# A change to a kernel

A Trainium2 kernel in Tile. Each change is traced through the code before it is run; then its result is given, and at the end why.

## The inputs

From the reference program:

~~~python
D_MODEL = 1024
BATCH = 1
SEQ = 512
DEPTH = 2
CTX_LEN = 256
GRID_W = 64
EPS = 1e-6
A_WIDTH = D_MODEL // 4
A_HEADS = 4
A_HEAD_DIM = A_WIDTH // A_HEADS
CHUNK = 128
B_WIDTH = D_MODEL // 2
B_HEADS = 4
B_V_DIM = B_WIDTH // B_HEADS
B_QK_DIM = B_V_DIM // 2
ROPE_AXIS_DIM = B_QK_DIM // 2
ROPE_THETA = 10000.0
Q_BLOCK = 128
C_WIDTH = D_MODEL // 4
C_CONV = 31
MIX_WIDTH = A_WIDTH + B_WIDTH + C_WIDTH
QK_COLS = B_HEADS * 2 * B_QK_DIM
COL_A = 0
COL_Q = COL_A + 2 * A_WIDTH
COL_K = COL_Q + QK_COLS
COL_V = COL_K + QK_COLS
COL_C = COL_V + B_WIDTH
IN_COLS = COL_C + 2 * C_WIDTH
D_FF = ((8 * D_MODEL // 3 + 127) // 128) * 128
FFN_CONV = 3
kernel_name = "hybrid_diff_gmlp_conformer_dit"
F32 = jnp.float32
_drawn_inputs = setup_inputs
def setup_inputs(seed: int = 0) -> dict:
    key = jax.random.key(seed)
    ks = jax.random.split(key, 30)
    L = DEPTH
    def nrm(i, shape, s):
        return jax.random.normal(ks[i], shape, F32) * s
    return {
        "x": nrm(0, (BATCH, SEQ, D_MODEL), 1.0),
        "c": nrm(1, (BATCH, D_MODEL), 1.0),
        "ctx": nrm(2, (BATCH, CTX_LEN, D_MODEL), 1.0),
        "c_ctx": nrm(3, (D_MODEL,), 1.0),
        "w_mod": nrm(4, (L, D_MODEL, 6 * D_MODEL), D_MODEL ** -0.5),
        "b_mod": nrm(5, (L, 6 * D_MODEL), 0.02),
        "norm1_g": 1.0 + nrm(6, (L, D_MODEL), 0.05),
        "w_in": nrm(7, (L, D_MODEL, IN_COLS), D_MODEL ** -0.5),
        "ln_v_g": 1.0 + nrm(8, (L, A_WIDTH), 0.05),
        "ln_v_b": nrm(9, (L, A_WIDTH), 0.02),
        "w_s": nrm(10, (L, A_HEADS, CHUNK, CHUNK), CHUNK ** -0.5),
        "b_s": nrm(11, (L, A_HEADS, CHUNK), 0.02),
        "q_norm_g": 1.0 + nrm(12, (L, B_QK_DIM), 0.05),
        "k_norm_g": 1.0 + nrm(13, (L, B_QK_DIM), 0.05),
        "lam_q1": nrm(14, (L, B_QK_DIM), 0.1),
        "lam_k1": nrm(15, (L, B_QK_DIM), 0.1),
        "lam_q2": nrm(16, (L, B_QK_DIM), 0.1),
        "lam_k2": nrm(17, (L, B_QK_DIM), 0.1),
        "subln_g": 1.0 + nrm(18, (L, B_V_DIM), 0.05),
        "conv_w": nrm(19, (L, C_CONV, C_WIDTH), C_CONV ** -0.5),
        "conv_b": nrm(20, (L, C_WIDTH), 0.02),
        "ln_c_g": 1.0 + nrm(21, (L, C_WIDTH), 0.05),
        "ln_c_b": nrm(22, (L, C_WIDTH), 0.02),
        "w_out": nrm(23, (L, MIX_WIDTH, D_MODEL), MIX_WIDTH ** -0.5),
        "norm2_g": 1.0 + nrm(24, (L, D_MODEL), 0.05),
        "w_gate": nrm(25, (L, D_MODEL, D_FF), D_MODEL ** -0.5),
        "w_val": nrm(26, (L, D_MODEL, D_FF), D_MODEL ** -0.5),
        "ffn_conv_w": nrm(27, (L, FFN_CONV, D_FF), FFN_CONV ** -0.5),
        "ffn_conv_b": nrm(28, (L, D_FF), 0.02),
        "w_down": nrm(29, (L, D_FF, D_MODEL), D_FF ** -0.5),
    }
def setup_inputs(seed=0):
    import zlib
    import numpy as np
    out = dict(_drawn_inputs(seed))
    spreads = {}
    factors = {'ln_v_g': 3.47,
     'ln_v_b': 8.0,
     'b_s': 8.0,
     'q_norm_g': 6.689,
     'k_norm_g': 6.219,
     'subln_g': 2.737,
     'conv_b': 8.0,
     'ln_c_g': 4.409,
     'ln_c_b': 8.0,
     'ffn_conv_b': 5.245}
    for name, (base, spread) in spreads.items():
        noise = np.random.default_rng([zlib.crc32(name.encode()), seed]).standard_normal(out[name].shape)
        drawn = base * np.exp(spread * noise) if base else spread * noise
        out[name] = __import__('jax').numpy.asarray(drawn.astype(out[name].dtype))
    for name, factor in factors.items():
        out[name] = (out[name] * factor).astype(out[name].dtype)
    return out
~~~

## The kernel

This version passes the check below.

~~~python
import math
from contextlib import ExitStack
import numpy as np
import concourse.bass as bass
import concourse.tile as tile
from concourse import mybir
from concourse._compat import with_exitstack
F32 = mybir.dt.float32
F32R = mybir.dt.float32r
AF = mybir.ActivationFunctionType
ALU = mybir.AluOpType
AX = mybir.AxisListType
PSUM = bass.MemoryType.PSUM
P = 128
DM = 1024
KD = DM // P
LAT = 512
CTX = 256
TOK = LAT + CTX
DEPTH = 2
GRID_W = 64
EPS = 1e-6
HEADS = 4
QKD = 64
AW = 256
IN_COLS = 2560
COL_A, COL_Q, COL_K, COL_V, COL_C = 0, 512, 1024, 1536, 2048
CONV = 31
PAD = CONV // 2
DFF = 2816
NJ = DFF // P
NLT = LAT // P
NCT = CTX // P
CBUF = PAD + LAT + PAD + CTX + PAD
COUT = LAT + PAD + CTX
ROPE_THETA = 10000.0
NOSYNC = mybir.DependencyInfo(mybir.DependencyClass.NoSync, mybir.DependencyReason.DATA)
T_LNEXP, T_SIGM, T_GELU, T_SILU = 6, 2, 11, 18
CMODE = (0,)
CFIN = (-1, -1)
MDVE, MPE, MATT0, MATT1 = (4,), (2,), (), (3,)
CLOW = (4000, 4000)
HP = 600
RAWB = 2
SCP = 100
RLOW = 100
KXB = 4
FTB = 2
def lam_init_of(l):
    return 0.8 - 0.6 * math.exp(-0.3 * l)
@with_exitstack
def tile_backbone(
    ctx: ExitStack,
    tc: tile.TileContext,
    xin, cT, cvec, w_modN, w_modT, b_mod, norm1_g, norm2_g, w_in, w_out, w_gv, w_down,
    w_sT, b_s, lnv_gb, qk_g, lam_qk, subln_g, conv_w, conv_b, lnc_g, lnc_b,
    fconv_w, fconv_b, rope, eye, out,
):
    nc = tc.nc
    V, S, G, T = nc.vector, nc.scalar, nc.gpsimd, nc.tensor
    tab = {"load": None, "since": []}
    def table(set_id):
        ld = mybir.InstLoadActFuncSet(name=nc.get_next_instruction_name(), engine=mybir.EngineType.Activation,
                                      act_func_set_id=set_id, ins=[], outs=[])
        r = S.add_instruction(ld)
        for i in tab["since"]:
            tc.add_manual_dep(r.ins, i.name, NOSYNC, reason="activation table order")
        tab["load"], tab["since"] = r.ins, [r.ins]
    def act(out, in_, func, **kw):
        r = S.activation(out, in_, func, **kw)
        tab["since"].append(r.ins)
        tc.add_manual_dep(r.ins, tab["load"].name, NOSYNC, reason="activation table order")
        return r
    def low(n):
        return tc.high_priority(offset=-n)
    def sub_lo(o, a, hi, eng=None):
        (eng or V).tensor_sub(o, a, hi.bitcast(F32))
    def pool(stack, name, side, **kw):
        return stack.enter_context(tc.tile_pool(name=name, bufs=1, side=side, reuse_waits="tile", **kw))
    def psum_pool(stack, name):
        return stack.enter_context(tc.tile_pool(name=name, bufs=1, space=PSUM, reuse_waits="tile"))
    pers = pool(ctx, "pers", "left")
    wp = pool(ctx, "wp", "left")
    xT = pers.tile([P, KD, TOK], F32, name="xT")
    ident = pers.tile([P, P], F32, name="ident")
    ones = pers.tile([P, P], F32, name="ones")
    epsm = pers.tile([P, P], F32, name="epsm")
    epst = pers.tile([P, 1], F32, name="epst")
    cs = pers.tile([P, KD, 2], F32, name="cs")
    modv = pers.tile([P, DEPTH, 2, 6, KD], F32, name="modv")
    bmod = pers.tile([P, DEPTH, 6, KD], F32, name="bmod")
    ng = pers.tile([P, DEPTH, 2, KD], F32, name="ng")
    amod = pers.tile([P, DEPTH, 2, 2, KD], F32, name="amod")
    vecs = pers.tile([P, DEPTH, 2, 4], F32, name="vecs")
    cw = pers.tile([P, DEPTH, 2, CONV], F32, name="cw")
    fw = pers.tile([P, DEPTH, NJ, 3], F32, name="fw")
    fb = pers.tile([P, DEPTH, NJ], F32, name="fb")
    bst = pers.tile([P, DEPTH, HEADS], F32, name="bst")
    sublt = pers.tile([P, DEPTH], F32, name="sublt")
    nc.sync.dma_start(out=cs, in_=cT)
    nc.sync.dma_start(out=ident, in_=eye)
    for k in range(KD):
        nc.sync.dma_start(out=xT[:, k], in_=xin[:, k])
    nc.sync.dma_start(out=bmod, in_=b_mod)
    nc.sync.dma_start(out=ng[:, :, 0], in_=norm1_g)
    nc.sync.dma_start(out=ng[:, :, 1], in_=norm2_g)
    V.memset(ones, 1.0)
    V.memset(epsm, P * EPS)
    V.memset(epst, EPS)
    table(T_SILU)
    act(cs, cs, AF.Silu)
    def load_consts():
        nc.sync.dma_start(out=vecs[:, :, :, 0], in_=conv_b)
        nc.sync.dma_start(out=vecs[:, :, :, 1], in_=lnc_g)
        nc.sync.dma_start(out=vecs[:, :, :, 2], in_=lnc_b)
        nc.sync.dma_start(out=cw, in_=conv_w)
        nc.sync.dma_start(out=bst, in_=b_s)
        nc.sync.dma_start(out=sublt, in_=subln_g)
        nc.sync.dma_start(out=fw, in_=fconv_w)
        nc.sync.dma_start(out=fb, in_=fconv_b)
    def mod_rows(i, half, ps, tag, bufs, mrow, rp, rtag, rb, then=None):
        acc = ps.tile([2, 512], F32, tag=tag, name="mr", bufs=bufs)
        c0 = i * DM + half * 512
        for k2 in range(KD // 2):
            raw = rp.tile([P, 2, 512], F32, tag=rtag, name="mraw", bufs=rb)
            nc.sync.dma_start(out=raw, in_=w_modN[2 * k2 * P:(2 * k2 + 2) * P, c0:c0 + 512].rearrange(
                "(a p) n -> p a n", p=P))
            for a in range(2):
                k = 2 * k2 + a
                T.matmul(acc, cs[:, k], raw[:, a], start=k == 0, stop=k == KD - 1)
        if then:
            then()
        S.copy(mrow, acc)
        tr = ps.tile([P, 4, 2], F32, tag=tag, name="mt", bufs=bufs)
        for f in range(4):
            T.transpose(tr[:, f], mrow[:, f * P:(f + 1) * P], ident[:2, :2])
        f0 = 4 * half
        V.tensor_add(modv[:, 0, :, i, f0:f0 + 4], tr.rearrange("p f s -> p s f"),
                     bmod[:, 0, i, f0:f0 + 4].unsqueeze(1).to_broadcast([P, 2, 4]))
    def mod_dots(mp, csil, l, i, f, streams):
        w = mp.tile([P, DM], F32, tag="mraw", name="mraw", bufs=3)
        nc.sync.dma_start(out=w, in_=w_modT[MT[l, i], f])
        for s in streams:
            junk = w if s == streams[-1] else mp.tile([P, DM], F32, tag="junk", name="junk", bufs=1)
            V.tensor_tensor_reduce(
                out=junk, in0=w, in1=csil[:, s], scale=1.0, scalar=bmod[:, l, i, f:f + 1],
                op0=ALU.mult, op1=ALU.add, accum_out=modv[:, l, s, i, f:f + 1],
            )
    def mod_scale(l, n, f0, f1, streams):
        for s in streams:
            V.scalar_tensor_tensor(
                out=amod[:, l, s, n, f0:f1], in0=modv[:, l, s, 3 * n + 1, f0:f1], scalar=1.0,
                in1=ng[:, l, n, f0:f1], op0=ALU.add, op1=ALU.mult,
            )
    MT = {(0, 0): 0, (0, 3): 1, (0, 4): 2, (0, 5): 3}
    MT.update({(1, i): 4 + i for i in range(6)})
    lo_n = [0]
    def wload(src, shape):
        raw = wp.tile([P] + shape, F32, tag="raw", name="raw", bufs=RAWB)
        nc.sync.dma_start(out=raw, in_=src)
        return raw
    def wsplit(src, shape, eng="mix", raw=None):
        raw = raw or wload(src, shape)
        hi = wp.tile([P] + shape, F32R, tag="hi", name="whi", bufs=2)
        lo = wp.tile([P] + shape, F32R, tag="lo", name="wlo", bufs=2)
        lo_n[0] += 1
        with tc.high_priority(offset=400):
            S.copy(hi, raw)
            e = V if eng == "dve" else G if eng == "pool" or lo_n[0] % 2 else V
            sub_lo(lo, raw, hi, e)
        return hi, lo
    def mm3(o, lhi, llo, rhi, rlo, start, stop):
        T.matmul(o, lhi, rhi, start=start, stop=False)
        T.matmul(o, lhi, rlo, start=False, stop=False)
        T.matmul(o, llo, rhi, start=False, stop=stop)
    SEG = ((0, LAT), (LAT, TOK))
    class Norm:
        def __init__(self, np_):
            self.p = np_
            self.ss = np_.tile([P, TOK], F32, tag="nss", name="nss", bufs=1)
            self.rs = np_.tile([P, TOK], F32, tag="nrs", name="nrs", bufs=1)
        def add(self, k, s):
            a, b = SEG[s]
            if k == 0:
                S.activation(self.ss[:, a:b], xT[:, k, a:b], AF.Square)
            else:
                sq = self.p.tile([P, 512], F32, tag="nsq", name="nsq", bufs=2)
                S.activation(sq[:, :b - a], xT[:, k, a:b], AF.Square)
                V.tensor_add(self.ss[:, a:b], self.ss[:, a:b], sq[:, :b - a])
        def rstd(self, s, ps, tag, bufs):
            a, b = SEG[s]
            pm = ps.tile([P, 512], F32, tag=tag, name="nps", bufs=bufs)
            T.matmul(pm[:, :b - a], ones, self.ss[:, a:b], start=True, stop=True)
            act(self.rs[:, a:b], pm[:, :b - a], AF.Ln, bias=epst, scale=1.0 / DM)
            act(self.rs[:, a:b], self.rs[:, a:b], AF.Exp, scale=-0.5)
        def apply(self, l, n, s, k, hhi, hlo):
            a, b = SEG[s]
            t = self.p.tile([P, 512], F32, tag="nsq", name="nt", bufs=2)
            V.scalar_tensor_tensor(
                out=t[:, :b - a], in0=xT[:, k, a:b], scalar=amod[:, l, s, n, k:k + 1],
                in1=self.rs[:, a:b], op0=ALU.mult, op1=ALU.mult)
            sh = modv[:, l, s, 3 * n, k:k + 1]
            S.activation(hhi[:, k, a:b], t[:, :b - a], AF.Identity, bias=sh)
            V.scalar_tensor_tensor(
                out=hlo[:, k, a:b], in0=t[:, :b - a], scalar=sh,
                in1=hhi[:, k, a:b].bitcast(F32), op0=ALU.add, op1=ALU.subtract)
    nstack = ctx.enter_context(ExitStack())
    norm = None
    for l in range(DEPTH):
        last = l == DEPTH - 1
        NT_KV = NLT + NCT
        NT = NLT if last else NLT + NCT
        toks = LAT if last else TOK
        nseg = 1 if last else 2
        lam0 = lam_init_of(l)
        layer = ExitStack()
        mix = pool(layer, f"mix{l}", "right")
        yACh = mix.tile([P, 4, toks], F32R, name="yACh")
        yACl = mix.tile([P, 4, toks], F32R, name="yACl")
        nlam = mix.tile([P, 1], F32, name="nlam")
        sA = mix.tile([P, 2], F32, name="sA")
        hstack = ExitStack()
        hp = pool(hstack, f"h1_{l}", "right")
        hhi = hp.tile([P, KD, TOK], F32R, name="hhi")
        hlo = hp.tile([P, KD, TOK], F32R, name="hlo")
        cacc = mix.tile([P, 2, COUT], F32, name="cacc")
        cin = mix.tile([P, 2, CBUF], F32, name="cin")
        with ExitStack() as ph:
            sac = ExitStack()
            sp = pool(sac, f"s1_{l}", "left")
            ps = psum_pool(ph, f"ps1_{l}")
            def wsrc(col, k2):
                return w_in[l, 2 * k2 * P:(2 * k2 + 2) * P, col:col + 512].rearrange("(a p) n -> p a n", p=P)
            if l == 0:
                norm = Norm(sp)
                mrow = sp.tile([2, 512], F32, name="mrow")
                for k in range(KD):
                    norm.add(k, 0)
                    norm.add(k, 1)
                csil = sp.tile([P, 2, DM], F32, name="csil")
                mod_rows(1, 0, ps, "aux", 2, mrow, sp, "mraw", 3, lambda: nc.sync.dma_start(out=csil, in_=cvec))
                act(csil, csil, AF.Silu)
                table(T_LNEXP)
                for s in range(2):
                    norm.rstd(s, ps, "aux", 2)
                mod_scale(0, 0, 0, 4, (0, 1))
                pre = {}
                for half in range(2):
                    if half:
                        mod_rows(1, 1, ps, "aux", 2, mrow, sp, "mraw", 3)
                        mod_scale(0, 0, 4, 8, (0, 1))
                    for f in range(4 * half, 4 * half + 4):
                        mod_dots(sp, csil, 0, 0, f, (0, 1))
                        for s in range(2):
                            norm.apply(l, 0, s, f, hhi, hlo)
                        if f < 2:
                            pre[f] = wload(wsrc(COL_C, f), [2, 512])
                load_consts()
            else:
                table(T_LNEXP)
                pre = {}
                for s in range(2):
                    norm.rstd(s, ps, "aux", 2)
                for k in range(KD):
                    for s in range(2):
                        norm.apply(l, 0, s, k, hhi, hlo)
            lq = sp.tile([P, 4, QKD], F32, name="lq")
            nc.sync.dma_start(out=lq, in_=lam_qk[l])
            V.tensor_mul(lq[:, 0:2], lq[:, 0:2], lq[:, 2:4])
            V.tensor_reduce(out=sA, in_=lq[:, 0:2], op=ALU.add, axis=AX.X)
            act(sA, sA, AF.Exp)
            V.scalar_tensor_tensor(out=nlam, in0=sA[:, 1:2], scalar=-lam0, in1=sA[:, 0:1],
                                   op0=ALU.add, op1=ALU.subtract)
            G.memset(cin, 0.0)
            def proj_tok(col, tiles):
                pt = {t: ps.tile([P, 512], F32, tag="acc", name="acc", bufs=6) for t in tiles}
                for k2 in range(KD // 2):
                    wh, wl = wsplit(wsrc(col, k2), [2, 512])
                    for a in range(2):
                        k = 2 * k2 + a
                        for t in tiles:
                            sl = slice(t * P, (t + 1) * P)
                            T.matmul(pt[t], hhi[:, k, sl], wh[:, a], start=k == 0, stop=False)
                            T.matmul(pt[t], hhi[:, k, sl], wl[:, a], start=False, stop=False)
                            T.matmul(pt[t], hlo[:, k, sl], wh[:, a], start=False, stop=k == KD - 1)
                return pt
            pc = [[ps.tile([P, 512], F32, tag="acc" if s == 0 or m < 2 else "aux", name="accC",
                           bufs=6 if s == 0 or m < 2 else 2) for m in range(4)] for s in range(nseg)]
            for k2 in range(KD // 2):
                wh, wl = wsplit(wsrc(COL_C, k2), [2, 512], raw=pre.get(k2))
                for a in range(2):
                    k = 2 * k2 + a
                    for s in range(nseg):
                        t0, t1 = SEG[s]
                        for m in range(4):
                            ms = slice(m * P, (m + 1) * P)
                            mm3(pc[s][m][:, :t1 - t0], wh[:, a, ms], wl[:, a, ms], hhi[:, k, t0:t1], hlo[:, k, t0:t1],
                                k == 0, k == KD - 1)
            table(T_SIGM)
            for s in range(nseg):
                n = SEG[s][1] - SEG[s][0]
                o0 = PAD if s == 0 else 2 * PAD + LAT
                for c in range(2):
                    sg = sp.tile([P, 512], F32, tag="nsq", name="csg", bufs=2)
                    act(sg[:, :n], pc[s][2 + c][:, :n], AF.Sigmoid)
                    V.tensor_mul(cin[:, c, o0:o0 + n], pc[s][c][:, :n], sg[:, :n])
            if l == 0:
                with low(RLOW):
                    for i in MDVE:
                        for f in range(KD):
                            mod_dots(sp, csil, 0, i, f, (0, 1))
                    for i in MPE:
                        for half in range(2):
                            mod_rows(i, half, ps, "aux", 2, mrow, sp, "mraw", 3)
            pa = proj_tok(COL_A, range(NT))
            u = sp.tile([P, NT, AW], F32, name="u")
            v = sp.tile([P, NT, AW], F32, name="v")
            mv = sp.tile([P, NT, 2], F32, name="mv")
            lnv = sp.tile([P, 2, AW], F32, name="lnv")
            yA = sp.tile([P, NT, AW], F32, name="yA")
            nc.sync.dma_start(out=lnv, in_=lnv_gb[l])
            table(T_GELU)
            for t in range(NT):
                act(v[:, t], pa[t][:, AW:], AF.Gelu_apprx_tanh)
                act(u[:, t], pa[t][:, :AW], AF.Gelu_apprx_tanh)
            for t in range(NT):
                st6 = sp.tile([P, 6], F32, tag="st6", name="st6", bufs=2)
                V.bn_stats(out=st6, in_=v[:, t])
                V.bn_aggr(out=mv[:, t], in_=st6)
            rv = sp.tile([P, NT], F32, name="rv")
            nb = sp.tile([P, NT], F32, name="nb")
            table(T_LNEXP)
            act(rv, mv[:, :, 1], AF.Ln, bias=epst)
            act(rv, rv, AF.Exp, scale=-0.5)
            V.scalar_tensor_tensor(out=nb, in0=mv[:, :, 0], scalar=-1.0, in1=rv, op0=ALU.mult, op1=ALU.mult)
            vbh = sp.tile([P, NT, AW], F32R, name="vbh")
            vbl = sp.tile([P, NT, AW], F32R, name="vbl")
            for t in range(NT):
                S.activation(v[:, t], v[:, t], AF.Identity, bias=nb[:, t:t + 1], scale=rv[:, t:t + 1])
            G.tensor_mul(v, v, lnv[:, 0].unsqueeze(1).to_broadcast([P, NT, AW]))
            G.tensor_add(v, v, lnv[:, 1].unsqueeze(1).to_broadcast([P, NT, AW]))
            S.copy(vbh, v)
            sub_lo(vbl, v, vbh)
            wsh, wsl = wsplit(w_sT[l], [HEADS, P])
            for h in range(HEADS):
                pg = ps.tile([P, NT, 64], F32, tag="aux", name="pg", bufs=2)
                hs = slice(h * 64, (h + 1) * 64)
                mm3(pg, wsh[:, h], wsl[:, h], vbh[:, :, hs], vbl[:, :, hs], True, True)
                V.scalar_tensor_tensor(
                    out=yA[:, :, hs], in0=pg, scalar=bst[:, l, h:h + 1], in1=u[:, :, hs],
                    op0=ALU.add, op1=ALU.mult)
            for c in range(2):
                for t0 in range(0, NT, 4):
                    tn = min(4, NT - t0)
                    pt = ps.tile([P, 4, P], F32, tag="aux", name="pt", bufs=2)
                    for t in range(tn):
                        T.transpose(pt[:, t], yA[:, t0 + t, c * P:(c + 1) * P], ident)
                    osl = (slice(None), c, slice(t0 * P, (t0 + tn) * P))
                    src = pt[:, :tn].rearrange("p t q -> p (t q)")
                    S.copy(yACh[osl], src)
                    sub_lo(yACl[osl], src, yACh[osl])
            sac.close()
            kvs = ExitStack()
            kv = pool(kvs, f"kv{l}", "left")
            kTh = kv.tile([P, HEADS, TOK], F32R, name="kTh")
            kTl = kv.tile([P, HEADS, TOK], F32R, name="kTl")
            vh = kv.tile([P, NT_KV, 512], F32R, name="vh")
            vl = kv.tile([P, NT_KV, 512], F32R, name="vl")
            qt = [kv.tile([P, 512], F32, name=f"q{t}") for t in range(NT)]
            sp = pool(ph, f"s1b_{l}", "left")
            ropet = sp.tile([P, 2, NLT, QKD], F32, name="ropet")
            nc.sync.dma_start(out=ropet, in_=rope)
            gbase = sp.tile([P, 2, 2, QKD], F32, name="gbase")
            GC = sp.tile([P, 2, NLT, QKD], F32, name="GC")
            GS = sp.tile([P, 2, NLT, QKD], F32, name="GS")
            nc.sync.dma_start(out=gbase, in_=qk_g[l])
            V.tensor_scalar_mul(gbase[:, 0], gbase[:, 0], QKD ** -0.5)
            for j in range(2):
                G.tensor_mul(GC[:, j], ropet[:, 0], gbase[:, j, 0].unsqueeze(1).to_broadcast([P, NLT, QKD]))
                G.tensor_mul(GS[:, j], ropet[:, 1], gbase[:, j, 1].unsqueeze(1).to_broadcast([P, NLT, QKD]))
            def qk_tile(x, t, j, r):
                sq = sp.tile([P, 512], F32, tag="qsq", name="qsq", bufs=2)
                r2 = sp.tile([P, 8], F32, tag="r2", name="r2", bufs=2)
                nw = sp.tile([P, 8], F32, tag="nw", name="nw", bufs=2)
                S.activation(sq, x, AF.Square)
                V.tensor_reduce(out=r, in_=sq.rearrange("p (g d) -> p g d", d=QKD), op=ALU.add, axis=AX.X)
                act(r2, r, AF.Ln, bias=epst, scale=1.0 / QKD)
                act(r2, r2, AF.Exp, scale=-0.5)
                V.tensor_scalar(out=r, in0=r, scalar1=-0.5 / QKD, scalar2=-0.5 * EPS, op0=ALU.mult, op1=ALU.add)
                V.tensor_mul(nw, r2, r2)
                V.tensor_mul(nw, nw, r)
                V.scalar_tensor_tensor(out=r, in0=nw, scalar=1.5, in1=r2, op0=ALU.add, op1=ALU.mult)
                x3 = x.rearrange("p (g d) -> p g d", d=QKD)
                if t < NLT:
                    x5 = x.rearrange("p (g a s d) -> p g a s d", a=2, s=2, d=16)
                    sq5 = sq.rearrange("p (g a s d) -> p g a s d", a=2, s=2, d=16)
                    for s in range(2):
                        gsb = GS[:, j, t].rearrange("p (a s d) -> p a s d", a=2, s=2)[:, :, s]
                        G.tensor_mul(sq5[:, :, :, s], x5[:, :, :, 1 - s],
                                     gsb.unsqueeze(1).to_broadcast([P, 8, 2, 16]))
                    V.tensor_mul(x3, x3, GC[:, j, t].unsqueeze(1).to_broadcast([P, 8, QKD]))
                    V.tensor_add(x, x, sq)
                else:
                    V.tensor_mul(x3, x3, gbase[:, j, 0].unsqueeze(1).to_broadcast([P, 8, QKD]))
            pk_ = proj_tok(COL_K, range(NT_KV))
            for t in range(NT_KV):
                x = sp.tile([P, 512], F32, tag="kx", name="kx", bufs=KXB)
                with tc.high_priority(offset=HP):
                    S.copy(x, pk_[t])
                r = sp.tile([P, 8], F32, tag="rk", name="rk", bufs=2)
                qk_tile(x, t, 1, r)
                x3 = x.rearrange("p (g d) -> p g d", d=QKD)
                V.tensor_mul(x3, x3, r.unsqueeze(2).to_broadcast([P, 8, QKD]))
                pk = ps.tile([P, 4, P], F32, tag="aux", name="pk", bufs=2)
                for h in range(HEADS):
                    T.transpose(pk[:, h], x[:, h * P:(h + 1) * P], ident)
                with tc.high_priority(offset=HP):
                    S.copy(kTh[:, :, t * P:(t + 1) * P], pk)
                    sub_lo(kTl[:, :, t * P:(t + 1) * P], pk, kTh[:, :, t * P:(t + 1) * P])
            def c_finish(tag, bufs):
                for s in range(nseg):
                    a, b = SEG[s]
                    n = b - a
                    sl = slice(a + PAD * s, b + PAD * s)
                    w0, w1 = cin[:, 0, a:b], cin[:, 1, a:b]
                    V.tensor_add(w0, cacc[:, 0, sl], cacc[:, 1, sl])
                    pm = ps.tile([P, 512], F32, tag=tag, name="cm", bufs=bufs)
                    T.matmul(pm[:, :n], ones, w0, start=True, stop=True)
                    S.activation(w1, pm[:, :n], AF.Copy, scale=1.0 / AW)
                    for c in range(2):
                        V.tensor_sub(cacc[:, c, sl], cacc[:, c, sl], w1)
                    for c in range(2):
                        S.activation(cin[:, c, a:b], cacc[:, c, sl], AF.Square)
                    V.tensor_add(w0, w0, w1)
                    pv = ps.tile([P, 512], F32, tag=tag, name="cv", bufs=bufs)
                    T.matmul(pv[:, :n], ones, w0, start=True, stop=True)
                    act(w1, pv[:, :n], AF.Ln, bias=epst, scale=1.0 / AW)
                    act(w1, w1, AF.Exp, scale=-0.5)
                    for c in range(2):
                        V.tensor_mul(cacc[:, c, sl], cacc[:, c, sl], w1)
                table(T_SILU)
                for s in range(nseg):
                    a, b = SEG[s]
                    sl = slice(a + PAD * s, b + PAD * s)
                    for c in range(2):
                        act(cin[:, c, a:b], cacc[:, c, sl], AF.Silu, bias=vecs[:, l, c, 2:3], scale=vecs[:, l, c, 1:2])
                table(T_LNEXP)
                for s in range(nseg):
                    a, b = SEG[s]
                    for c in range(2):
                        S.copy(yACh[:, 2 + c, a:b], cin[:, c, a:b])
                        sub_lo(yACl[:, 2 + c, a:b], cin[:, c, a:b], yACh[:, 2 + c, a:b])
            cn = COUT if not last else LAT
            for c in range(2):
                S.activation(cacc[:, c, :cn], cin[:, c, :cn], AF.Identity,
                             bias=vecs[:, l, c, 0:1], scale=cw[:, l, c, 0:1])
            for j in range(1, CONV):
                for c in range(2):
                  with low(CLOW[l]):
                    V.scalar_tensor_tensor(
                        out=cacc[:, c, :cn], in0=cin[:, c, j:j + cn], scalar=cw[:, l, c, j:j + 1],
                        in1=cacc[:, c, :cn], op0=ALU.mult, op1=ALU.add)
            if CFIN[l] < 0:
                c_finish("aux", 2)
            order = list(range(NLT, NT)) + list(range(NLT))
            pq_ = proj_tok(COL_Q, order)
            for t in order:
                with tc.high_priority(offset=HP):
                    S.copy(qt[t], pq_[t])
            for t in order:
                r = sp.tile([P, 8], F32, tag="rk", name="rk", bufs=2)
                qk_tile(qt[t], t, 0, r)
                x3 = qt[t].rearrange("p (g d) -> p g d", d=QKD)
                V.tensor_mul(x3, x3, r.unsqueeze(2).to_broadcast([P, 8, QKD]))
            pv_ = proj_tok(COL_V, range(NT_KV))
            for t in range(NT_KV):
                with tc.high_priority(offset=HP):
                    S.copy(vh[:, t], pv_[t])
                    sub_lo(vl[:, t], pv_[t], vh[:, t])
        hstack.close()
        yp = pool(layer, f"y{l}", "right")
        yBh = yp.tile([P, 4, toks], F32R, name="yBh")
        yBl = yp.tile([P, 4, toks], F32R, name="yBl")
        def wout_part(part, psf, tag, bufs):
            yh, yl = (yACh, yACl) if part == 0 else (yBh, yBl)
            for mp2 in range(KD // 2):
                wh, wl = wsplit(w_out[l, part, mp2], [2, 4, P], "pool" if part == 0 else "dve")
                for s in range(nseg):
                    a, b = SEG[s]
                    for i in range(2):
                        m = 2 * mp2 + i
                        o = psf.tile([P, 512], F32, tag=tag, name="wo", bufs=bufs)
                        for k in range(4):
                            mm3(o[:, :b - a], wh[:, i, k], wl[:, i, k], yh[:, k, a:b], yl[:, k, a:b], k == 0, k == 3)
                        V.scalar_tensor_tensor(
                            out=xT[:, m, a:b], in0=o[:, :b - a], scalar=modv[:, l, s, 2, m:m + 1],
                            in1=xT[:, m, a:b], op0=ALU.mult, op1=ALU.add)
                        if part == 1:
                            norm.add(m, s)
        with ExitStack() as ph:
            sp = pool(ph, f"s2_{l}", "right")
            ps = psum_pool(ph, f"ps2_{l}")
            gsub = sp.tile([P, 1], F32, name="gsub")
            V.tensor_scalar_mul(gsub, sublt[:, l:l + 1], 1.0 - lam0)
            NQZ = 2
            zero = sp.tile([P, 2, 256], F32, tag="e", name="zero", bufs=4)
            V.memset(zero, 0.0)
            qz = [[sp.tile([P, 2, 256], F32R, name=f"qz{i}{z}") for z in range(2)] for i in range(NQZ)]
            for i in range(NQZ):
                for z in range(2):
                    V.tensor_copy(qz[i][z], zero)
            pairs = [(h, p) for h in range(HEADS) for p in range(2)]
            if not last:
                pairs = [(h, 2) for h in range(HEADS)] + pairs
            units = [(n, i) for n in range(len(pairs)) for i in range(2)]
            st = {}
            def q_prep(n):
                h, p = pairs[n]
                qh, ql = qz[n % NQZ]
                pq = ps.tile([P, 256], F32, tag="w", name="pq", bufs=3)
                for i in range(2):
                    T.transpose(pq[:, i * P:(i + 1) * P], qt[2 * p + i][:, h * P:(h + 1) * P], ident)
                for m in range(2):
                    rows = slice(64 * m, 64 * m + 64)
                    S.copy(qh[rows, m], pq[rows])
                    sub_lo(ql[rows, m], pq[rows], qh[rows, m])
            def scores(n, i):
                h, p = pairs[n]
                k0, nk = (0, 6) if p < 2 else (LAT, 2)
                qh, ql = qz[n % NQZ]
                e = []
                sm = sp.tile([P, 2], F32, tag="sm", name="sm", bufs=4)
                for m in range(2):
                    pss = ps.tile([P, 1024], F32, tag="s", name="pss", bufs=2)
                    for (a, b) in ([(0, 512), (512, 768)] if p < 2 else [(0, 256)]):
                        ksl = slice(k0 + a, k0 + b)
                        qs = slice(i * P, (i + 1) * P)
                        mm3(pss[:, a:b], qh[:, m, qs], ql[:, m, qs], kTh[:, h, ksl], kTl[:, h, ksl], True, True)
                    mx = sp.tile([P, 1], F32, tag="mx", name="mx", bufs=4)
                    V.tensor_reduce(out=mx, in_=pss[:, :nk * P], op=ALU.max, axis=AX.X, negate=True)
                    em = sp.tile([P, TOK], F32, tag="e", name="e", bufs=4)
                    act(em[:, :nk * P], pss[:, :nk * P], AF.Exp, bias=mx, accum_out=sm[:, m:m + 1])
                    e.append(em)
                st[n, i] = (e, sm)
            def combine(n, i):
                nk = 6 if pairs[n][1] < 2 else 2
                e, sm = st[n, i]
                cc = sp.tile([P, 1], F32, tag="cc", name="cc", bufs=4)
                dg = sp.tile([P, P], F32, tag="dg", name="dg", bufs=3)
                V.reciprocal(out=cc, in_=sm[:, 1:2])
                V.scalar_tensor_tensor(out=cc, in0=cc, scalar=nlam, in1=sm[:, 0:1], op0=ALU.mult, op1=ALU.mult)
                e0, e1 = e[0][:, :nk * P], e[1][:, :nk * P]
                mode = CMODE[(2 * n + i) % len(CMODE)]
                if mode == 0:
                    V.scalar_tensor_tensor(out=e0, in0=e1, scalar=cc, in1=e0, op0=ALU.mult, op1=ALU.add)
                else:
                    if mode == 1:
                        G.tensor_scalar(out=e1, in0=e1, scalar1=cc, scalar2=1.0, op0=ALU.mult, op1=ALU.mult)
                    else:
                        S.activation(e1, e1, AF.Copy, scale=cc)
                    G.tensor_add(e0, e0, e1)
                G.tensor_scalar(out=dg, in0=ident, scalar1=sm[:, 0:1], scalar2=sm[:, 0:1], op0=ALU.mult, op1=ALU.mult)
                st[n, i] = (e[0], dg)
            def transp(n, i):
                nk = 6 if pairs[n][1] < 2 else 2
                e, dg = st[n, i]
                if i == 0:
                    st[n] = (sp.tile([P, 6, 256], F32R, tag="ath", name="ath", bufs=2),
                             sp.tile([P, 6, 256], F32R, tag="atl", name="atl", bufs=2))
                ath, atl = st[n]
                for c0 in range(0, nk, 4):
                    cn_ = min(4, nk - c0)
                    pat = ps.tile([P, 4, P], F32, tag="w", name="pat", bufs=3)
                    for c in range(cn_):
                        T.transpose(pat[:, c], e[:, (c0 + c) * P:(c0 + c + 1) * P], ident)
                    osl = (slice(None), slice(c0, c0 + cn_), slice(i * P, (i + 1) * P))
                    S.copy(ath[osl], pat[:, :cn_])
                    sub_lo(atl[osl], pat[:, :cn_], ath[osl])
            def attn_v(n):
                h, p = pairs[n]
                k0, nk = (0, 6) if p < 2 else (LAT, 2)
                ath, atl = st[n]
                po = ps.tile([P, 256], F32, tag="w", name="po", bufs=3)
                hs = slice(h * P, (h + 1) * P)
                for c in range(nk):
                    kt = k0 // P + c
                    mm3(po, vh[:, kt, hs], vl[:, kt, hs], ath[:, c], atl[:, c], c == 0, c == nk - 1)
                o = sp.tile([P, 256], F32, tag="o", name="o", bufs=2)
                sq = sp.tile([P, 256], F32, tag="osq", name="osq", bufs=2)
                S.copy(o, po)
                S.activation(sq, o, AF.Square)
                st["sub", n] = (o, sq)
            def subln(n):
                h, p = pairs[n]
                o, sq = st["sub", n]
                pr = ps.tile([P, 256], F32, tag="w", name="pr", bufs=3)
                T.matmul(pr, ones, sq, start=True, stop=False)
                for i in range(2):
                    T.matmul(pr[:, i * P:(i + 1) * P], epsm, st[n, i][1], start=False, stop=i == 1)
                act(sq, pr, AF.Ln, scale=1.0 / P)
                act(sq, sq, AF.Exp, scale=-0.5)
                V.scalar_tensor_tensor(out=o, in0=o, scalar=gsub, in1=sq, op0=ALU.mult, op1=ALU.mult)
                ts = slice(p * 256, p * 256 + 256)
                S.copy(yBh[:, h, ts], o)
                sub_lo(yBl[:, h, ts], o, yBh[:, h, ts])
            q_prep(0)
            nu = len(units)
            for u in range(nu + 6):
                if u == CFIN[l]:
                    c_finish("w", 3)
                if u < nu:
                    n, i = units[u]
                    if i == 0 and n + 1 < len(pairs):
                        with tc.high_priority(offset=SCP):
                            q_prep(n + 1)
                    with tc.high_priority(offset=SCP):
                        scores(n, i)
                    combine(n, i)
                v = u - 1
                if 0 <= v < nu:
                    transp(*units[v])
                v = u - 2
                if 0 <= v < nu and units[v][1] == 1:
                    attn_v(units[v][0])
                v = u - 3
                if 0 <= v < nu and units[v][1] == 1:
                    subln(units[v][0])
            with low(20000):
                def att_rows(ii):
                    for i in ii:
                        for half in range(2):
                            mod_rows(i, half, ps, "f", 1, sp.tile([2, 512], F32, tag="e", name="mrow", bufs=4),
                                     wp, "raw", RAWB)
                if l == 0:
                    att_rows(MATT0)
                wout_part(0, ps, "f", 1)
                if l == 0:
                    att_rows(MATT1)
                    mod_scale(0, 1, 0, KD, (0, 1))
        kvs.close()
        if l == 0:
            np_ = pool(nstack, "norm", "left")
        norm = Norm(np_)
        with ExitStack() as ph:
            ps = psum_pool(ph, f"ps3_{l}")
            wout_part(1, ps, "acc", 8)
        layer.close()
        with ExitStack() as ph:
            hp = pool(ph, f"h2_{l}", "right")
            sp = pool(ph, f"s4_{l}", "left")
            ps = psum_pool(ph, f"ps4_{l}")
            hhi = hp.tile([P, KD, toks], F32R, name="hhi2")
            hlo = hp.tile([P, KD, toks], F32R, name="hlo2")
            table(T_LNEXP)
            for s in range(nseg):
                norm.rstd(s, ps, "acc", 8)
                for k in range(KD):
                    norm.apply(l, 1, s, k, hhi, hlo)
            table(T_SILU)
            if not last:
                csil = sp.tile([P, 2, DM], F32, name="csil")
                nc.sync.dma_start(out=csil, in_=cvec)
                act(csil, csil, AF.Silu)
                with low(3000):
                    for f in range(KD):
                        mod_dots(sp, csil, 0, 5, f, (0, 1))
            HJ = NJ // 2
            if not last:
                norm = Norm(np_)
            for half in range(2):
                gh = hp.tile([P, HJ, toks], F32R, tag="gh", name="gh", bufs=1)
                gl = hp.tile([P, HJ, toks], F32R, tag="gl", name="gl", bufs=1)
                for jj in range(HJ):
                    j = half * HJ + jj
                    pp = [[ps.tile([P, 512], F32, tag="acc", name="pp", bufs=8) for g in range(2)]
                          for s in range(nseg)]
                    for g in range(2):
                        wh, wl = wsplit(w_gv[l, j, g], [KD, P], "dve")
                        for k in range(KD):
                            for s in range(nseg):
                                a, b = SEG[s]
                                mm3(pp[s][g][:, :b - a], wh[:, k], wl[:, k], hhi[:, k, a:b], hlo[:, k, a:b],
                                    k == 0, k == KD - 1)
                    t = sp.tile([P, TOK], F32, tag="ft", name="ft", bufs=FTB)
                    for s in range(nseg):
                        a, b = SEG[s]
                        gp = pp[s][0]
                        n = b - a
                        S.activation(t[:, a:b], gp[:, :n], AF.Identity, bias=fb[:, l, j:j + 1], scale=fw[:, l, j, 1:2])
                        V.scalar_tensor_tensor(out=t[:, a + 1:b], in0=gp[:, 0:n - 1], scalar=fw[:, l, j, 0:1],
                                               in1=t[:, a + 1:b], op0=ALU.mult, op1=ALU.add)
                        V.scalar_tensor_tensor(out=t[:, a:b - 1], in0=gp[:, 1:n], scalar=fw[:, l, j, 2:3],
                                               in1=t[:, a:b - 1], op0=ALU.mult, op1=ALU.add)
                    act(t[:, :toks], t[:, :toks], AF.Silu)
                    for s in range(nseg):
                        a, b = SEG[s]
                        V.tensor_mul(t[:, a:b], t[:, a:b], pp[s][1][:, :b - a])
                    S.copy(gh[:, jj], t[:, :toks])
                    sub_lo(gl[:, jj], t[:, :toks], gh[:, jj])
                for mp2 in range(KD // 2):
                    pd = [[ps.tile([P, 512], F32, tag="acc", name="pd", bufs=8) for i in range(2)]
                          for s in range(nseg)]
                    j0 = 0
                    while j0 < HJ:
                        jn = min(4, HJ - j0)
                        wh, wl = wsplit(w_down[l, mp2, :, half * HJ + j0:half * HJ + j0 + jn], [jn, 256], "dve")
                        for jj in range(jn):
                            st_, sp_ = j0 + jj == 0, j0 + jj == HJ - 1
                            for s in range(nseg):
                                a, b = SEG[s]
                                for i in range(2):
                                    ms = slice(i * P, (i + 1) * P)
                                    mm3(pd[s][i][:, :b - a], wh[:, jj, ms], wl[:, jj, ms],
                                        gh[:, j0 + jj, a:b], gl[:, j0 + jj, a:b], st_, sp_)
                        j0 += jn
                    for s in range(nseg):
                        a, b = SEG[s]
                        for i in range(2):
                            m = 2 * mp2 + i
                            V.scalar_tensor_tensor(out=xT[:, m, a:b], in0=pd[s][i][:, :b - a],
                                                   scalar=modv[:, l, s, 5, m:m + 1],
                                                   in1=xT[:, m, a:b], op0=ALU.mult, op1=ALU.add)
                            if half == 1:
                                if last:
                                    nc.sync.dma_start(out=out[:, m], in_=xT[:, m, :LAT])
                                else:
                                    norm.add(m, s)
                if not last and half == 0:
                    with low(3000):
                        for f in range(KD):
                            mod_dots(sp, csil, 1, 1, f, (0, 1))
                            mod_dots(sp, csil, 1, 0, f, (0, 1))
                            mod_scale(1, 0, f, f + 1, (0, 1))
                        for f in range(KD):
                            for i in (2, 4, 3, 5):
                                mod_dots(sp, csil, 1, i, f, (0,))
                            mod_scale(1, 1, f, f + 1, (0,))
def _layout(inp):
    f = {k: np.asarray(v) for k, v in inp.items()}
    L = DEPTH
    def fm(a, n):
        return a.reshape(a.shape[0], n, P).transpose(2, 0, 1)
    xt = np.concatenate([f["x"][0], f["ctx"][0]], axis=0).T
    o = {}
    o["xin"] = xt.reshape(KD, P, TOK).transpose(1, 0, 2)
    o["cvec"] = np.broadcast_to(np.stack([f["c"][0], f["c_ctx"]])[None], (P, 2, DM))
    cc = np.stack([f["c"][0], f["c_ctx"]], axis=1)
    o["cT"] = cc.reshape(KD, P, 2).transpose(1, 0, 2)
    o["w_modN"] = f["w_mod"][0, :, :5 * DM]
    wm = f["w_mod"].transpose(0, 2, 1).reshape(L, 6, KD, P, DM)
    o["w_modT"] = np.concatenate([wm[0, [0, 3, 4, 5]], wm[1]])
    o["b_mod"] = fm(f["b_mod"], 6 * KD).reshape(P, L, 6, KD)
    o["norm1_g"] = fm(f["norm1_g"], KD)
    o["norm2_g"] = fm(f["norm2_g"], KD)
    o["w_in"] = f["w_in"]
    wo = f["w_out"].reshape(L, KD, P, KD // 2, 2, P)
    wo = np.stack([wo[:, [0, 1, 6, 7]], wo[:, 2:6]], axis=1)
    o["w_out"] = wo.transpose(0, 1, 4, 3, 5, 2, 6)
    gv = np.stack([f["w_gate"], f["w_val"]], axis=1)
    o["w_gv"] = gv.reshape(L, 2, KD, P, NJ, P).transpose(0, 4, 1, 3, 2, 5)
    o["w_down"] = f["w_down"].reshape(L, NJ, P, KD // 2, 256).transpose(0, 3, 2, 1, 4)
    o["w_sT"] = f["w_s"].transpose(0, 3, 1, 2)
    o["b_s"] = f["b_s"].transpose(2, 0, 1)
    o["lnv_gb"] = np.broadcast_to(np.stack([f["ln_v_g"], f["ln_v_b"]], axis=1)[:, None], (L, P, 2, AW))
    g = np.stack([f["q_norm_g"], f["k_norm_g"]], axis=1)
    gs = g.reshape(L, 2, 2, 2, 16)[:, :, :, ::-1].reshape(L, 2, QKD)
    o["qk_g"] = np.broadcast_to(np.stack([g, gs], axis=2)[:, None], (L, P, 2, 2, QKD))
    lam = np.stack([f["lam_q1"], f["lam_q2"], f["lam_k1"], f["lam_k2"]], axis=1)
    o["lam_qk"] = np.broadcast_to(lam[:, None], (L, P, 4, QKD))
    o["subln_g"] = f["subln_g"].T
    o["conv_w"] = f["conv_w"].transpose(0, 2, 1).reshape(L, 2, P, CONV).transpose(2, 0, 1, 3)
    o["conv_b"] = fm(f["conv_b"], 2)
    o["lnc_g"] = fm(f["ln_c_g"], 2)
    o["lnc_b"] = fm(f["ln_c_b"], 2)
    o["fconv_w"] = f["ffn_conv_w"].transpose(0, 2, 1).reshape(L, NJ, P, 3).transpose(2, 0, 1, 3)
    o["fconv_b"] = fm(f["ffn_conv_b"], NJ)
    rows = LAT // GRID_W
    row = np.repeat(np.arange(rows), GRID_W).astype(np.float32)
    col = np.tile(np.arange(GRID_W), rows).astype(np.float32)
    inv = np.float32(ROPE_THETA) ** (-np.arange(0, 32, 2, dtype=np.float32) / np.float32(32))
    ang = np.stack([row[:, None] * inv, col[:, None] * inv], axis=1).astype(np.float32)
    cos, sin = np.cos(ang), np.sin(ang)
    cc = np.stack([cos, cos], axis=2).reshape(LAT, QKD)
    ss = np.stack([-sin, sin], axis=2).reshape(LAT, QKD)
    o["rope"] = np.stack([cc, ss]).reshape(2, NLT, P, QKD).transpose(2, 0, 1, 3)
    o["eye"] = np.eye(P, dtype=np.float32)
    return {k: np.ascontiguousarray(v, dtype=np.float32) for k, v in o.items()}
_INS = ["xin", "cT", "cvec", "w_modN", "w_modT", "b_mod", "norm1_g", "norm2_g", "w_in", "w_out", "w_gv", "w_down",
        "w_sT", "b_s", "lnv_gb", "qk_g", "lam_qk", "subln_g", "conv_w", "conv_b", "lnc_g", "lnc_b",
        "fconv_w", "fconv_b", "rope", "eye"]
_BACC = {"dynamic_dma_scratch_size": 256}
_OUT = (P, KD, LAT)
def kernel(**inputs):
    import concourse.bacc as _bacc
    import concourse.tile as _tile
    from concourse import mybir as _mybir
    from concourse.bass_utils import run_bass_kernel_spmd as _run
    laid = _layout(inputs)
    nc = _bacc.Bacc("TRN2", target_bir_lowering=False, num_devices=1, **_BACC)
    arrays, args = {}, []
    for name in _INS:
        a = laid[name]
        arrays[f"in_{name}_dram"] = a
        args.append(nc.dram_tensor(f"in_{name}_dram", a.shape, _mybir.dt.from_np(a.dtype), kind="ExternalInput").ap())
    args.append(nc.dram_tensor("out_0_dram", _OUT, _mybir.dt.float32, kind="ExternalOutput").ap())
    with _tile.TileContext(nc) as tc:
        tile_backbone(tc, *args)
    r = _run(nc, [arrays], core_ids=[0])
    got = r.results[0]["out_0_dram"]
    return np.ascontiguousarray(got.transpose(2, 1, 0).reshape(1, LAT, DM))
~~~

## The check

Each version is built for the chip and then run in the instruction-level simulator with its race detector on. The run must end, and the outputs must be finite and agree with the reference within bounds. A version can fail by a data race, a semaphore race, a deadlock, NaN or inf, wrong values, a read of memory that it has not written, or a refusal by the build. The simulator fills memory that was never written with NaN and refuses most reads of bytes that still belong to an earlier tile. Tile gives a tile its slot at its first write; tiles of one tag take their slots in the order in which the code first writes them, while other ready work may be reordered; a deadlock over slots is found when the kernel is built.

## Change 1, to the kernel above

~~~diff
--- before.py
+++ after.py
@@ -37,6 +37,8 @@
 NOSYNC = mybir.DependencyInfo(mybir.DependencyClass.NoSync, mybir.DependencyReason.DATA)
 T_LNEXP, T_SIGM, T_GELU, T_SILU = 6, 2, 11, 18
 CMODE = (0,)
+NFILL = (1,1)
+FB, WB = 1, 3
 CFIN = (-1, -1)
 MDVE, MPE, MATT0, MATT1 = (4,), (2,), (), (3,)
 CLOW = (4000, 4000)
@@ -481,22 +483,22 @@
         yp = pool(layer, f"y{l}", "right")
         yBh = yp.tile([P, 4, toks], F32R, name="yBh")
         yBl = yp.tile([P, 4, toks], F32R, name="yBl")
-        def wout_part(part, psf, tag, bufs):
-            yh, yl = (yACh, yACl) if part == 0 else (yBh, yBl)
-            for mp2 in range(KD // 2):
-                wh, wl = wsplit(w_out[l, part, mp2], [2, 4, P], "pool" if part == 0 else "dve")
-                for s in range(nseg):
-                    a, b = SEG[s]
-                    for i in range(2):
-                        m = 2 * mp2 + i
-                        o = psf.tile([P, 512], F32, tag=tag, name="wo", bufs=bufs)
+        def wout(mp2, parts, psf, tag, bufs, eng):
+            w = [(wsplit(w_out[l, q, mp2], [2, 4, P], eng), (yACh, yACl) if q == 0 else (yBh, yBl)) for q in parts]
+            for s in range(nseg):
+                a, b = SEG[s]
+                for i in range(2):
+                    m = 2 * mp2 + i
+                    o = psf.tile([P, 512], F32, tag=tag, name="wo", bufs=bufs)
+                    for n, ((wh, wl), (yh, yl)) in enumerate(w):
                         for k in range(4):
-                            mm3(o[:, :b - a], wh[:, i, k], wl[:, i, k], yh[:, k, a:b], yl[:, k, a:b], k == 0, k == 3)
-                        V.scalar_tensor_tensor(
-                            out=xT[:, m, a:b], in0=o[:, :b - a], scalar=modv[:, l, s, 2, m:m + 1],
-                            in1=xT[:, m, a:b], op0=ALU.mult, op1=ALU.add)
-                        if part == 1:
-                            norm.add(m, s)
+                            mm3(o[:, :b - a], wh[:, i, k], wl[:, i, k], yh[:, k, a:b], yl[:, k, a:b],
+                                n == 0 and k == 0, n == len(w) - 1 and k == 3)
+                    V.scalar_tensor_tensor(
+                        out=xT[:, m, a:b], in0=o[:, :b - a], scalar=modv[:, l, s, 2, m:m + 1],
+                        in1=xT[:, m, a:b], op0=ALU.mult, op1=ALU.add)
+                    if 1 in parts:
+                        norm.add(m, s)
         with ExitStack() as ph:
             sp = pool(ph, f"s2_{l}", "right")
             ps = psum_pool(ph, f"ps2_{l}")
@@ -517,7 +519,7 @@
             def q_prep(n):
                 h, p = pairs[n]
                 qh, ql = qz[n % NQZ]
-                pq = ps.tile([P, 256], F32, tag="w", name="pq", bufs=3)
+                pq = ps.tile([P, 256], F32, tag="w", name="pq", bufs=WB)
                 for i in range(2):
                     T.transpose(pq[:, i * P:(i + 1) * P], qt[2 * p + i][:, h * P:(h + 1) * P], ident)
                 for m in range(2):
@@ -570,7 +572,7 @@
                 ath, atl = st[n]
                 for c0 in range(0, nk, 4):
                     cn_ = min(4, nk - c0)
-                    pat = ps.tile([P, 4, P], F32, tag="w", name="pat", bufs=3)
+                    pat = ps.tile([P, 4, P], F32, tag="w", name="pat", bufs=WB)
                     for c in range(cn_):
                         T.transpose(pat[:, c], e[:, (c0 + c) * P:(c0 + c + 1) * P], ident)
                     osl = (slice(None), slice(c0, c0 + cn_), slice(i * P, (i + 1) * P))
@@ -580,7 +582,7 @@
                 h, p = pairs[n]
                 k0, nk = (0, 6) if p < 2 else (LAT, 2)
                 ath, atl = st[n]
-                po = ps.tile([P, 256], F32, tag="w", name="po", bufs=3)
+                po = ps.tile([P, 256], F32, tag="w", name="po", bufs=WB)
                 hs = slice(h * P, (h + 1) * P)
                 for c in range(nk):
                     kt = k0 // P + c
@@ -593,7 +595,7 @@
             def subln(n):
                 h, p = pairs[n]
                 o, sq = st["sub", n]
-                pr = ps.tile([P, 256], F32, tag="w", name="pr", bufs=3)
+                pr = ps.tile([P, 256], F32, tag="w", name="pr", bufs=WB)
                 T.matmul(pr, ones, sq, start=True, stop=False)
                 for i in range(2):
                     T.matmul(pr[:, i * P:(i + 1) * P], epsm, st[n, i][1], start=False, stop=i == 1)
@@ -607,7 +609,7 @@
             nu = len(units)
             for u in range(nu + 6):
                 if u == CFIN[l]:
-                    c_finish("w", 3)
+                    c_finish("w", WB)
                 if u < nu:
                     n, i = units[u]
                     if i == 0 and n + 1 < len(pairs):
@@ -625,15 +627,16 @@
                 v = u - 3
                 if 0 <= v < nu and units[v][1] == 1:
                     subln(units[v][0])
-            with low(20000):
+            if True:
                 def att_rows(ii):
                     for i in ii:
                         for half in range(2):
-                            mod_rows(i, half, ps, "f", 1, sp.tile([2, 512], F32, tag="e", name="mrow", bufs=4),
+                            mod_rows(i, half, ps, "f", FB, sp.tile([2, 512], F32, tag="e", name="mrow", bufs=4),
                                      wp, "raw", RAWB)
                 if l == 0:
                     att_rows(MATT0)
-                wout_part(0, ps, "f", 1)
+                for mp2 in range(NFILL[l]):
+                    wout(mp2, (0,), ps, "f", FB, "pool")
                 if l == 0:
                     att_rows(MATT1)
                     mod_scale(0, 1, 0, KD, (0, 1))
@@ -643,7 +646,10 @@
         norm = Norm(np_)
         with ExitStack() as ph:
             ps = psum_pool(ph, f"ps3_{l}")
-            wout_part(1, ps, "acc", 8)
+            for mp2 in range(NFILL[l], KD // 2):
+                wout(mp2, (0, 1), ps, "acc", 8, "dve")
+            for mp2 in range(NFILL[l]):
+                wout(mp2, (1,), ps, "acc", 8, "dve")
         layer.close()
         with ExitStack() as ph:
             hp = pool(ph, f"h2_{l}", "right")
~~~

### Trace

1. The diff, hunk by hunk.
 - Hunk 1 adds constants `NFILL = (1,1)` and `FB, WB = 1, 3`.
 - Hunk 2 replaces `wout_part(part, ...)` with `wout(mp2, parts, ...)`. This touches tags `raw`/`hi`/`lo` in `wp`, the PSUM output tile `o`, `xT` and `norm.add`.
 - Hunks 3 to 7 replace `bufs=3` on tag `w` with `WB`.
 - Hunk 8 removes `with low(20000)`, passes `FB` for tag `f`, and runs `wout(mp2, (0,), ...)` for `NFILL[l]` trips.
 - Hunk 9 makes phase 3 run `range(NFILL[l], KD // 2)` with parts (0, 1), then `range(NFILL[l])` with part (1,).

2. Names and bank counts. `WB` = 3 and `FB` = 1 equal the old literals. In `ps2`, tag `s` holds [P, 1024] fp32, which is 4 KiB or 2 banks, with 2 buffers: 4 banks. Tag `w` has 3 and tag `f` has 1. The total is 8, and a partition has 8 banks of 2 KiB. In `ps3`, tag `acc` with 8 buffers takes 8 banks. Neither total changes.

3. Coverage of w_out. Part 0 runs for mp2 = 0 in phase 2. Parts 0 and 1 run for mp2 = 1, 2, 3 in phase 3, and part 1 for mp2 = 0 last. Every (part, mp2) pair occurs once, and each product is gated by `modv[:, l, s, 2, m:m + 1]` and added to `xT[:, m, a:b]`. The residual itself is complete.

4. Accumulation flags. With parts (0, 1), `n == 0 and k == 0` starts only the first matmul, and `n == len(w) - 1 and k == 3` stops only the last. Eight `mm3` calls, 24 matmuls, go into one `o` of 512 fp32 columns at most, one bank. With a single part, start is at k = 0 and stop at k = 3. The Trainium skill's PSUM page says the first matmul of a group clears the bits of the bank and later ones accumulate. Each `o` owns its bank, so the groups are sound.

5. Can the two splits of one trip deadlock over slots? In `wout(1, (0, 1), ...)` the list makes two `wsplit` calls before any matmul. Each takes one `raw`, one `hi` and one `lo`; bufs are 2, 2 and 2. The first pair takes slot 0 and the second slot 1, so both fit. The next trip's splits need the previous trip's matmuls to end, and those depend on nothing later. No cycle forms.

6. Lifetime of `yACh`/`yACl`. Phase 3 now reads them. They live in `mix`, a pool of `layer`, and `layer.close()` comes after both phase 3 loops. `kvs.close()` frees only the left-side `kv` pool. The reads find live tiles.

7. Removal of `low(20000)`. The block is still last in code order on tags `e`, `f` and `raw`. In `mod_rows`, `acc` is read by `S.copy(mrow, acc)` before `tr` takes the only `f` slot, and `tr` is read by `V.tensor_add` before the next `acc`. Priority moves only ready work; dependencies stay tracked. `mod_scale(0, 1, ...)` needs index 4 of `modv`, written under `MDVE` in the first phase. Index 3 is written by `att_rows(MATT1)` before `norm.apply`. Index 2 comes from `MPE`, before `wout(0, (0,), ...)`. Nothing here is read early.

8. What order of m does `norm.add(m, s)` see? Before the change, mp2 ran 0, 1, 2, 3 in part 1, so m = 0, 1, ..., 7 for each s. Now the first phase 3 loop starts at mp2 = 1:
 - mp2 = 1: s = 0 gives m = 2, 3; s = 1 (layer 0) gives m = 2, 3.
 - mp2 = 2: m = 4, 5.
 - mp2 = 3: m = 6, 7.
 - then mp2 = 0 from the second loop: m = 0, 1.
 The test `if 1 in parts` is true in all of these, so `norm.add` runs for each. The phase 2 call has parts (0,), so it adds nothing.

9. Is `Norm.add` independent of order? Its code branches on the index:
 `if k == 0: S.activation(self.ss[:, a:b], xT[:, k, a:b], AF.Square)`
 else it squares into `sq` and runs `V.tensor_add(self.ss[:, a:b], self.ss[:, a:b], sq[:, :b - a])`.
 The k = 0 branch is the only initialiser of `ss`. It must be the first call per segment.

10. Who writes `ss` before the first m = 2 add? `norm = Norm(np_)` stands just before the phase and makes a fresh `nss` tile, [P, 768] fp32, 3072 bytes per partition. The constructor holds only `tile()` calls and no memset. In layer 0 the pool `norm` is itself new, opened on the left after `kvs.close()`. The earlier `Norm(sp)` is a different tile in a closed pool. So the first access to `ss[:, 0:512]` is the VectorE `tensor_add` for m = 2, s = 0, which reads it as `in0` while also being its first write. The bytes are either never written or left from tiles of earlier pools such as `s1_0`, `kv0` or `s1b_0`. No line gives this tile a value first.

11. Can reordering rescue it? The m = 0 `activation` is written later in code, after the `tensor_add` calls that touch the same bytes. Dependencies follow code order, so the write of m = 0 stays behind the reads and writes for m = 2 to 7. The bad read occurs on every schedule.

12. What if the read were tolerated? The call for m = 0 would overwrite `ss` with the square of block 0, and m = 1 would add to it. `ss` would then hold 2 of the 8 blocks. `norm.rstd` with `scale=1.0 / DM` would give a mean square about a quarter of the true one, and the second norm would be roughly doubled. That is a wrong value in both layers, but it is met later than the read.

13. Other uses of `Norm.add`: the start of layer 0 runs k = 0..7 in order, and the w_down loop runs mp2 = 0..3 with half 1, so m = 0 comes first. Only phase 3 is broken.

14. Weighing. Bank counts, accumulation flags, slot order and lifetimes hold. Two faults follow from the rotated mp2 order, both certain: the read of uninitialised `nss` at m = 2, and the later overwrite at m = 0. The first in execution is the read, in layer 0, segment 0. A refusal of a read of memory that was never written, or that still holds another tile's data, is forecast. NaN spreading or wrong values are the less likely labels for the same fault.

Verdict before the run: it reads memory that it has not written, or goes out of bounds (chance of passing: 2 in 100).

### Result

The version read memory that it had not written, or went out of bounds.

~~~text
RuntimeError: Attempt to read data for sbuf tensor nss_3339 (id: 500) accessed memory that's potentially conflicting with
  - kTh_953 (line 367, id: 159)
~~~

## Trying a fix

Steps 9 and 10 found it: `nss_3339` is the fresh `nss` first touched at m = 2, and `kTh_953`, line 367, is the `kv0` tile formerly there. The repair makes each segment's first call initialise, which keeps the new mp2 order.

~~~diff
--- before.py
+++ after.py
@@ -182,7 +182,9 @@
             self.ss = np_.tile([P, TOK], F32, tag="nss", name="nss", bufs=1)
             self.rs = np_.tile([P, TOK], F32, tag="nrs", name="nrs", bufs=1)
+            self.live = set()
         def add(self, k, s):
             a, b = SEG[s]
-            if k == 0:
+            if s not in self.live:
+                self.live.add(s)
                 S.activation(self.ss[:, a:b], xT[:, k, a:b], AF.Square)
             else:
~~~

Each `Norm` starts with an empty set, so the first `add` of every segment writes `ss` by `Square`, and the other seven blocks add to it in any order. Callers that begin at m = 0 behave as before, and no tile is added. The sum's rounding order shifts slightly. A second fault in phase 3 could have hidden behind the early stop, but the build already accepted its slots and the remaining dependencies are tracked. Chance of passing: 93 in 100.

The patched version passed the check.

The run confirms that starting each segment by its first `add` call removes the unwritten read, and the simulator's check passes; the patched version was not run on a chip. It cures the fault and gives up neither the split nor the order of mp2. Putting the part (1,) loop before the joined one would also put m = 0 first, at the cost of that order.

## Why change 1 failed

The deciding rule comes from the code: in `Norm.add` only the `if k == 0:` branch writes `self.ss` without reading it, so a segment's sum is right only if m = 0 comes first. In the kernel before the change, `wout_part(1, ...)` counted mp2 from 0, and that protected the branch.

A chip would be harmed too (not run): by the code, the late m = 0 write discards the six earlier blocks, leaving blocks 0 and 1 of eight, so the second norm's scale is about doubled.

The trace in hindsight. The forecast was right. Steps 8 to 10 decided it: mp2 starting at 1, the `k == 0` branch, and no earlier write to `nss`. Step 10 left open whether the bytes were unwritten or old; the message settles that they conflict with an earlier tile, in one of the pools it named. Step 7 says the block is "still last in code order on tags `e`, `f` and `raw`"; for `raw` that is false, since phase 3 calls `wsplit`, which takes `raw` from `wp`, after it. The conclusion there does not depend on it. The second fault, the m = 0 overwrite of step 12, is absent from the patched version, whose first add per segment is m = 2 in phase 3, so that m = 0 is added like the rest.

To carry over. When a change rotates or splits a loop that feeds an accumulator, check whether the accumulator's first write is tied to index 0 or to the call that really comes first.
